# A change to a kernel

A Trainium2 kernel in Tile. Each change is traced through the code before it is run; then its result is given, and at the end why.

## The inputs

From the reference program:

~~~python
D_MODEL = 1024
BATCH = 1
SEQ = 1024
DEPTH = 2
MEM_LEN = 256
N_MIXERS = 4
GROUP_WIDTH = D_MODEL // N_MIXERS
HEAD_DIM = 64
GROUP_HEADS = GROUP_WIDTH // HEAD_DIM
Q_BLOCK = 128
RET_CHUNK = 128
RET_THETA = 10000.0
CONV_WIDTH = 4
LRU_C = 8.0
RWKV_W_RANK = 64
RWKV_A_RANK = 64
RWKV_V_RANK = 32
RWKV_G_RANK = 128
RWKV_GN_EPS = 64e-5
XATTN_HEADS = 4
XATTN_HEAD_DIM = D_MODEL // XATTN_HEADS
D_FF = 4 * D_MODEL
NORM_EPS = 1e-6
FOX_WIDTH = 3 * GROUP_WIDTH + GROUP_HEADS
LRU_WIDTH = 2 * GROUP_WIDTH
RWKV_WIDTH = 3 * GROUP_WIDTH + RWKV_W_RANK + RWKV_A_RANK + RWKV_G_RANK
RET_WIDTH = 4 * GROUP_WIDTH
FOX_OFF = 0
LRU_OFF = FOX_OFF + FOX_WIDTH
RWKV_OFF = LRU_OFF + LRU_WIDTH
RET_OFF = RWKV_OFF + RWKV_WIDTH
IN_WIDTH = RET_OFF + RET_WIDTH
kernel_name = 'hybrid_parallel_heads_decoder'
F32 = jnp.float32
~~~

The reference program's inputs, by name, type and shape:

~~~text
x: float32 [1, 1024, 1024]
mem: float32 [1, 256, 1024]
norm_mix_pre: float32 [2, 1024]
norm_mix_post: float32 [2, 1024]
norm_xa_pre: float32 [2, 1024]
norm_xa_post: float32 [2, 1024]
norm_mem: float32 [2, 1024]
norm_mlp_pre: float32 [2, 1024]
norm_mlp_post: float32 [2, 1024]
w_in: float32 [2, 1024, 3332]
w_out: float32 [2, 1024, 1024]
fox_f_bias: float32 [2, 4]
lru_conv_w: float32 [2, 4, 256]
lru_conv_b: float32 [2, 256]
lru_ra_w: float32 [2, 4, 64, 64]
lru_ra_b: float32 [2, 256]
lru_ri_w: float32 [2, 4, 64, 64]
lru_ri_b: float32 [2, 256]
lru_lambda: float32 [2, 256]
rwkv_mu: float32 [2, 1024]
rwkv_w0: float32 [2, 256]
rwkv_w2: float32 [2, 64, 256]
rwkv_a0: float32 [2, 256]
rwkv_a2: float32 [2, 64, 256]
rwkv_g2: float32 [2, 128, 256]
rwkv_k_k: float32 [2, 256]
rwkv_k_a: float32 [2, 256]
rwkv_r_k: float32 [2, 4, 64]
rwkv_gn_w: float32 [2, 256]
rwkv_gn_b: float32 [2, 256]
rwkv_v0: float32 [1, 256]
rwkv_v1: float32 [1, 256, 32]
rwkv_v2: float32 [1, 32, 256]
ret_gn_w: float32 [2, 256]
xa_wq: float32 [2, 1024, 1024]
xa_wk: float32 [2, 1024, 1024]
xa_wv: float32 [2, 1024, 1024]
xa_wo: float32 [2, 1024, 1024]
mlp_w1: float32 [2, 1024, 4096]
mlp_w2: float32 [2, 4096, 1024]
~~~

## The kernel

This version passes the check below. Parts that the changes do not touch are left out, as marked.

~~~python
from contextlib import ExitStack
import concourse.bass as bass
import concourse.tile as tile
from concourse import mybir
F32 = mybir.dt.float32
F32R = mybir.dt.float32r
BF16 = mybir.dt.bfloat16
AF = mybir.ActivationFunctionType
ALU = mybir.AluOpType
AX = mybir.AxisListType
PSUM = bass.MemoryType.PSUM
DRAM = bass.MemoryType.DRAM
D = 1024
S = 1024
MEM = 256
L = 2
G = 256
FF = 4096
EPS = 1e-6
GN_EPS = 64e-5
NT = S // 128
PP = {}
LAG = 2
N0, N1, LRU_N, RET0 = 3, 3, 3, 20
def _pp_layout():
    off = 0
    for name, n in (
        ("mu", 8), ("w0", 2), ("a0", 2), ("k_k", 2), ("k_a", 2), ("r_k", 2), ("v0", 2),
        ("conv_w", 8), ("conv_b", 2), ("ra_b", 2), ("ri_b", 2), ("lam", 2), ("ret_w", 2),
        ("gn_w", 4), ("gn_b", 4), ("f_b", 4),
    ):
        PP[name] = (off, n)
        off += n
    return off
NPP = _pp_layout()
def seq(*gens):
    for g in gens:
        yield from g
def alternate(*gens):
    gens = list(gens)
    while gens:
        gens = [g for g in gens if next(g, gens) is not gens]
        yield
class Kern:
    def __init__(self, ctx, tc, I, out):
        self.tc = tc
        self.nc = tc.nc
        self.I = I
        self.out = out
        pool = lambda name, **kw: ctx.enter_context(tc.tile_pool(name=name, **kw))
        self.cst = pool("cst", bufs=1)
        self.sm = pool("sm", bufs=2)
        self.big = pool("big", bufs=1)
        self.ps = pool("ps", bufs=1, space=PSUM)
        self.dr = pool("dr", bufs=1, space=DRAM)
        self.n = 0
        self.regctx = None
        self.nb = {"h": 16, "r": 16, "wr": 2, "wh": 5, "wl": 5, "x": 2, "xs": 2, "g": 2}
        self.npb = {"d": 2, "u": 4, "r": 2}
    def nm(self, s):
        self.n += 1
        return f"{s}_{self.n}"
    def open_region(self, name):
        if self.regctx is not None:
            self.regctx.close()
        self.regctx = ExitStack()
        self.reg = self.regctx.enter_context(self.tc.tile_pool(name=self.nm("reg" + name), bufs=1, reuse_waits="tile"))
    def slot(self, tag, shape=(128, 1024), dtype=F32, name="t"):
        return (self.reg if tag == "r" else self.big).tile(list(shape), dtype, name=self.nm(name), tag=tag, bufs=self.nb[tag])
    def psum(self, tag, shape=(128, 512), name="p"):
        full = self.ps.tile([128, 512], F32, name=self.nm(name), tag="ps_" + tag, bufs=self.npb[tag])
        n = 1
        for s in shape[1:]:
            n *= s
        ap = full[0:shape[0], 0:n]
        if len(shape) == 3:
            ap = ap.rearrange("p (a b) -> p a b", a=shape[1])
        elif len(shape) == 4:
            ap = ap.rearrange("p (a b c) -> p a b c", a=shape[1], b=shape[2])
        return ap
    def small(self, shape, tag, bufs=2):
        return self.sm.tile(list(shape), F32, name=self.nm(tag), tag=tag, bufs=bufs)
    def dram(self, shape, name):
        return self.dr.tile(list(shape), F32, name=self.nm(name), tag=self.nm("d" + name))
    def dma(self, out, in_):
        return self.nc.sync.dma_start(out, in_)
    def consts(self):
        nc = self.nc
        self.ident = self.cst.tile([128, 128], F32, name="ident")
        self.dma(self.ident, self.I["ident"])
        self.identb = self.cst.tile([128, 128], BF16, name="identb")
# ... lines 92 to 94 left out
        self.cmaskb = self.cst.tile([128, 128], BF16, name="cmaskb")
        nc.vector.tensor_copy(self.cmaskb, cm)
        self.neghalf = self.cst.tile([128, 16], F32, name="neghalf")
        nc.vector.memset(self.neghalf, -0.5)
        self.pp = self.cst.tile([128, L, NPP], F32, name="pp")
        self.dma(self.pp, self.I["pp"].rearrange("l p n -> p l n"))
        self.pd = self.cst.tile([128, L, 24], F32, name="pd")
        pp, pd = self.pp, self.pd
        def col(name):
            o, n = PP[name]
            return pp[:, :, o:o + n]
        for i, name in enumerate(("w0", "a0", "v0", "ra_b", "ri_b", "ret_w")):
            nc.vector.tensor_scalar(pd[:, :, 2 * i:2 * i + 2], col(name), 0.5, None, ALU.mult)
        nc.vector.tensor_scalar(pd[:, :, 12:14], col("k_a"), -1.0, 1.0, ALU.mult, ALU.add)
# ... lines 109 to 111 left out
        nc.scalar.activation(t, lam, AF.Abs)
        nc.scalar.activation(t, t, AF.Exp, scale=-1.0)
        nc.scalar.activation(t, t, AF.Ln, bias=1.0)
        m = self.small([128, L, 2], "lam1", 1)
# ... lines 116 to 118 left out
    def par(self, l, name, i, rows=slice(0, 128)):
        o, n = PP[name]
        return self.pp[rows, l, o + i:o + i + 1]
    def half(self, l, name, i):
        o = 2 * ("w0", "a0", "v0", "ra_b", "ri_b", "ret_w").index(name)
        return self.pd[:, l, o + i:o + i + 1]
    def split(self, h, lo, src):
        self.nc.scalar.copy(h, src)
        self.nc.vector.tensor_tensor(lo, src, h, ALU.subtract)
    def wunit(self, src, n=1024, tags=("wh", "wl")):
        raw = self.slot("wr", name="wraw")
        self.dma(raw[:, 0:n], src)
        h = self.slot(tags[0], dtype=F32R, name="wh")
        lo = self.slot(tags[1], dtype=F32R, name="wl")
        self.split(h[:, 0:n], lo[:, 0:n], raw[:, 0:n])
        return h, lo
    def mm3(self, ps, wh, wl, xh, xl, first, last):
        mm = self.nc.tensor.matmul
        mm(ps, wh, xl, start=first, stop=False)
        mm(ps, wh, xh, start=False, stop=False)
        mm(ps, wl, xh, start=False, stop=last)
    def dense_fm_y(self, units, hT, evac, ahead=3, paired=0):
        units = list(units)
        n = len(units) - paired
        ws = [self.wunit(u) for _, u in units[0:ahead]]
        for i, half in [(i, h) for i in range(n) for h in (0, 1)] + [(i, h) for h in (0, 1) for i in range(n, n + paired)]:
            if half == 0 and i + ahead < len(units):
                ws.append(self.wunit(units[i + ahead][1]))
            wh, wl = (w.rearrange("p (k c) -> p k c", k=8) for w in ws[i])
            ps = self.psum("d")
            for k in range(8):
                xh, xl = hT[half][k // 2]
                self.mm3(ps, wh[:, k], wl[:, k], xh[:, k % 2], xl[:, k % 2], k == 0, k == 7)
                if k < 7:
                    yield
            evac(units[i][0], half, ps)
            yield
    def mm3m(self, ps, xh, xl, wh, wl, first, last):
        mm = self.nc.tensor.matmul
        mm(ps, xl, wh, start=first, stop=False)
        mm(ps, xh, wh, start=False, stop=False)
        mm(ps, xh, wl, start=False, stop=last)
    def dense_fm(self, units, hT, evac, group=4, halves=(0, 1), ws=None):
        units = list(units)
        for g0 in range(0, len(units), group):
            if ws is None or g0:
                ws = [self.wunit(u) for _, u in units[g0:g0 + group]]
            for half in halves:
                for j, (m, _) in enumerate(units[g0:g0 + group]):
                    wh, wl = (w.rearrange("p (k c) -> p k c", k=8) for w in ws[j])
                    ps = self.psum("d")
                    for k in range(8):
                        xh, xl = hT[half][k // 2]
                        self.mm3(ps, wh[:, k], wl[:, k], xh[:, k % 2], xl[:, k % 2], k == 0, k == 7)
                    evac(m, half, ps)
        return ws
    def rstd(self, ss, n, eps, k=1, ph=""):
        nc = self.nc
        t = self.small([128, max(k, 1)], "rs0" + ph, 3)
        nc.gpsimd.tensor_scalar(t[:, 0:k], ss, 1.0 / n, eps, ALU.mult, ALU.add)
        r = self.small([128, max(k, 1)], "rs1" + ph, 3)
        nc.gpsimd.tensor_tensor(r[:, 0:k], t[:, 0:k], self.neghalf[:, 0:k], ALU.pow)
        return r[:, 0:k]
    def gain(self, l, i):
        g = self.slot("g", name="gain")
        self.dma(g, self.I["gains"][l, i:i + 1, :].partition_broadcast(128))
        return g
    def new_hT(self, tag):
        r = []
        for half in range(2):
            r.append([
                tuple(self.slot(tag, (128, 2, 512), F32R, name="hT") for _ in range(2))
                for _ in range(4)
            ])
        return r
    def hT_half(self, tag):
        return [
            tuple(self.slot(tag, (128, 2, 512), F32R, name="hT") for _ in range(2))
            for _ in range(4)
        ]
    def scaled(self, x, g):
        nc = self.nc
        xs = self.slot("xs", name="xsn")
        ss = self.small([128, 1], "ssn", 3)
        nc.scalar.activation(xs, x, AF.Square, accum_out=ss)
        r = self.rstd(ss, D, EPS)
        nc.vector.scalar_tensor_tensor(xs, x, r, g, ALU.mult, ALU.mult)
        return xs
    def turn(self, xs, dst, c0, pst="u"):
        nc = self.nc
        for b in range(2):
            pt = self.psum(pst, (128, 4, 128), "pt")
            for j in range(4):
                k = 4 * b + j
                nc.tensor.transpose(pt[:, j, :], xs[:, k * 128:(k + 1) * 128], self.ident)
            for j in range(2):
                h, lo = dst(2 * b + j)
                self.split(h[:, :, c0:c0 + 128], lo[:, :, c0:c0 + 128], pt[:, 2 * j:2 * j + 2, :])
    def pre_norm(self, x, g, dst, c0):
        self.turn(self.scaled(x, g), dst, c0)
    def post_norm(self, ya, yb, x, g, pst="u"):
        nc = self.nc
        V = nc.vector
# ... lines 222 to 228 left out
        for y, sl in ((ya, slice(0, 512)), (yb, slice(512, 1024))):
            V.tensor_tensor(y, y, g[:, sl], ALU.mult)
            V.scalar_tensor_tensor(x[:, sl], y, r, x[:, sl], ALU.mult, ALU.add)
    def turn_late(self, late, dst, tag, pst="u"):
        xs, tt = late.pop(0)
        half, c0 = tt // 4, (tt % 4) * 128
        if tt % 4 == 0:
            dst[half] = self.hT_half(tag)
        self.turn(xs, lambda kp: dst[half][kp], c0, pst)
    def load_x(self, xd, tt):
        x = self.slot("x", name="x")
        self.dma(x, xd[tt])
        return x
    def out_proj(self, w, src, gpost, gpre, xin, xout, tw, tag, dst):
        ws = [[], []]
        def weights(n):
            for kp in range(4):
                u = self.wunit(w[n, kp], tags=("wh", "wl") if n == 0 else (tw, tw))
                ws[n].append(tuple(t.rearrange("p (k c) -> p k c", k=2) for t in u))
        weights(0)
        gp = gn = None
        late = []
        for half in range(2):
            ops, y0 = [], []
            for n in range(2):
                for j in range(4):
                    tt = 4 * half + j
                    if n == 0:
# ... lines 257 to 261 left out
                        self.split(mh, ml, raw)
                        ops.append((mh, ml))
                    elif ws[1] == []:
                        weights(1)
                        gp = self.gain(*gpost)
                        gn = self.gain(*gpre)
                    mh, ml = ops[j]
                    ps = self.psum("d" if n else "u")
                    for k in range(8):
                        wh, wl = ws[n][k // 2]
                        self.mm3m(ps, mh[:, k], ml[:, k], wh[:, k % 2], wl[:, k % 2], k == 0, k == 7)
                        if k < 7:
                            yield
                    if n == 0:
                        y0.append(ps)
                    else:
                        x = self.load_x(xin, tt)
                        self.post_norm(y0[j], ps, x, gp, "r")
                        self.dma(xout[tt], x)
                        late.append((self.scaled(x, gn), tt))
                    if len(late) > 2 or late and n == 0:
                        self.turn_late(late, dst, tag, "r")
                    yield
        while late:
            self.turn_late(late, dst, tag, "r")
    def first_norm(self):
        gn = self.gain(0, 0)
        xin = self.xd[0]
        dst = [None, None]
        for tt in range(NT):
            half, c0 = tt // 4, (tt % 4) * 128
            if tt % 4 == 0:
                dst[half] = self.hT_half("h")
            x = self.load_x(xin, tt)
            self.pre_norm(x, gn, lambda kp: dst[half][kp], c0)
        return dst
    def spill(self, dst, half, ps, st, scale=1.0):
        nc = self.nc
        if half == 0:
            st[0] = self.slot("xs", name="spl")
        nc.scalar.activation(st[0][:, 512 * half:512 * half + 512], ps, AF.Copy, scale=scale)
        if half == 1:
            self.dma(dst, st[0])
    def w_in_fm(self, l, units, hT, dsts, scale=1.0):
        nc = self.nc
        W = self.I["w_fm"]
        def evac(m, half, ps):
            st = self.slot("xs", (128, 512), name="spl")
            nc.scalar.activation(st, ps, AF.Copy, scale=scale)
            self.dma(dsts[m][:, 512 * half:512 * half + 512], st)
        yield from self.dense_fm_y([(i, W[l, m]) for i, m in enumerate(units)], hT, evac)
    def w_in_tm(self, hT, w, dst):
        nc = self.nc
        ws = [self.wunit(w[kp]) for kp in range(4)]
        ws = [tuple(t.rearrange("p (k c) -> p k c", k=2) for t in u) for u in ws]
        for tt in range(NT):
            half, c0 = tt // 4, (tt % 4) * 128
            ps = self.psum("d")
            for k in range(8):
                xh, xl = hT[half][k // 2]
                wh, wl = ws[k // 2]
                self.mm3m(ps, xh[:, k % 2, c0:c0 + 128], xl[:, k % 2, c0:c0 + 128], wh[:, k % 2], wl[:, k % 2],
                          k == 0, k == 7)
                if k < 7:
                    yield
            st = self.slot("xs", (128, 512), name="spt")
            nc.scalar.copy(st, ps)
            self.dma(dst[tt], st)
            yield
    def w_in_vf(self, l, hT, dst):
        nc = self.nc
        W = self.I["w_vf"]
        ws = []
        for k0, n in ((0, 3), (3, 3), (6, 2)):
            h, lo = self.wunit(W[l, :, k0 * 260:(k0 + n) * 260], n * 260)
            for j in range(n):
                ws.append((h[:, j * 260:(j + 1) * 260], lo[:, j * 260:(j + 1) * 260]))
        for tt in range(NT):
            half, c0 = tt // 4, (tt % 4) * 128
            ps = self.psum("d", (128, 260))
            for k in range(8):
                xh, xl = hT[half][k // 2]
                wh, wl = ws[k]
                self.mm3m(ps, xh[:, k % 2, c0:c0 + 128], xl[:, k % 2, c0:c0 + 128], wh, wl, k == 0, k == 7)
                if k % 2:
                    yield
            st = self.slot("xs", (128, 260), name="spt")
            nc.scalar.copy(st, ps)
            self.dma(dst[tt], st)
            yield
    def q(self, shape=(128, 2, 256), name="rq", dtype=F32):
        return self.reg.tile(list(shape), dtype, name=self.nm(name), tag="q", bufs=32)
    def rwkv_setup(self, l, proj, vout, vfirst, mixd):
        st = dict(l=l, proj=proj, vout=vout, vfirst=vfirst, mixd=mixd)
        halo = self.small([128, 8, 1], f"halo{l}", 1)
        self.nc.vector.memset(halo, 0.0)
        M = self.small([128, 2, 64], "M", 2)
        self.nc.vector.memset(M, 0.0)
        c = self.q((128, 512), "rwc")
        self.dma(c, self.I["rwkc"][:, 0:512])
        sc = self.q((128, 288), "rws")
        self.dma(sc, self.I["rwkc"][:, 512:800])
        w = self.q((128, 512), "rww")
        self.dma(w, self.I["rw_w"][l, :, 0:512])
        st.update(halo=halo, M=M, msk=c[:, 0:128], bon=c[:, 128:256],
                  sel=c[0:4, 256:512].rearrange("p (a b) -> p a b", a=2), scm=sc[:, 0:256], m16=sc[:, 256:288],
                  w2a2=w[:, 0:256], g2=w[:, 256:512])
        if l > 0:
            v = self.q((128, 320), "rwv")
            self.dma(v, self.I["rw_w"][l, :, 512:832])
            st.update(v1=v[:, 0:64].rearrange("p (a b) -> p a b", a=2), v2=v[0:32, 64:320])
        return st
    def rwkv_prep(self, st, qr, o):
        nc = self.nc
        V, A, P, T = nc.vector, nc.scalar, nc.gpsimd, nc.tensor
# ... lines 377 to 381 left out
        R = self.q
        BON = st["bon"]
        o["qr"] = qr
        def shifted(i, E):
# ... lines 386 to 389 left out
            for ct in range(2):
                A.activation(d[:, ct], raw[:, ct], AF.Copy, scale=self.pd[:, l, 16 + 2 * i + ct:17 + 2 * i + ct])
                A.activation(raw[:, ct], raw[:, ct], AF.Copy, scale=self.par(l, "mu", 2 * i + ct))
            E.tensor_tensor(d[:, :, 1:256], d[:, :, 1:256], raw[:, :, 0:255], ALU.add)
            hl = halo[:, 2 * i:2 * i + 2, :]
# ... lines 395 to 399 left out
        A.activation(wg[0:64, 0], wg[0:64, 0], AF.Tanh)
        A.activation(wg[:, 1], wg[:, 1], AF.Tanh, scale=0.5)
        V.tensor_scalar(wg[:, 1], wg[:, 1], 0.5, 0.5, ALU.mult, ALU.add)
        k = shifted(1, V)
# ... lines 404 to 407 left out
        for ct in range(2):
            T.matmul(pu[:, ct], st["w2a2"][0:64, ct * 128:ct * 128 + 128], wg[0:64, 0], start=True, stop=True)
            A.activation(ld[:, ct], pu[:, ct], AF.Tanh, bias=self.half(l, "w0", ct), scale=0.5)
        c1 = -0.5 * float(2.718281828459045 ** -0.5)
        V.tensor_scalar(c2(ld), c2(ld), c1, c1, ALU.mult, ALU.add)
# ... lines 413 to 415 left out
        A.activation(c2(Pt), c2(cum), AF.Exp)
        A.activation(c2(cum), c2(cum), AF.Exp, scale=-1.0)
        Pinv = cum
        pend = self.small([128, 2, 4], "pend", 3)
# ... lines 420 to 424 left out
        for ct in range(2):
            T.matmul(pu[:, ct], st["w2a2"][64:128, ct * 128:ct * 128 + 128], wg[64:128, 0], start=True, stop=True)
            A.activation(a[:, ct], pu[:, ct], AF.Tanh, bias=self.half(l, "a0", ct), scale=0.5)
        V.tensor_scalar(c2(a), c2(a), 0.5, 0.5, ALU.mult, ALU.add)
        yield
# ... lines 430 to 436 left out
        for ct in range(2):
            A.activation(kk2[:, ct], k[:, ct], AF.Square, scale=self.par(l, "k_k", ct))
        yield
        pss = self.psum("u", (128, 2, 4))
# ... lines 441 to 466 left out
        AR = [R((128, 4, 2, 64), name="AR") for _ in range(2)]
        BK = [R((128, 4, 2, 64), name="BK") for _ in range(2)]
        V.tensor_tensor(c2(a), c2(kn), c2(a), ALU.mult)
        for ct in range(2):
            V.scalar_tensor_tensor(AR[ct][:, :, 0, 1:64], ch(Pt[:, ct])[:, :, 0:63], -1.0, ch(kn[:, ct])[:, :, 1:64],
                                   ALU.mult, ALU.mult)
            A.activation(AR[ct][:, :, 0, 0:1], ch(kn[:, ct])[:, :, 0:1], AF.Copy, scale=-1.0)
            for h in range(2):
                rs = slice(64 * h, 64 * h + 64)
# ... lines 476 to 501 left out
        X = [R((128, 4, 128), name="X") for _ in range(2)]
# ... lines 503 to 541 left out
    def rwkv_solve(self, st, o):
        nc = self.nc
        V, A, P, T = nc.vector, nc.scalar, nc.gpsimd, nc.tensor
        R = self.q
        Aa, td, qr = o["Aa"], o["td"], o["qr"]
        B = R((32, 2, 16, 16), name="Tb")
# ... lines 548 to 550 left out
        W = [R((128, 2, 2, 2, 64), name="W") for _ in range(2)]
# ... lines 552 to 650 left out
    def rwkv_chain(self, st, o):
        nc = self.nc
        V, A, P, T = nc.vector, nc.scalar, nc.gpsimd, nc.tensor
        AR, Ar, X, Rs, W, AkV, pend = (o[n] for n in ("AR", "Ar", "X", "Rs", "W", "AkV", "pend"))
        M = st["M"]
        heads = [(ct, h, slice(64 * h, 64 * h + 64)) for ct in range(2) for h in range(2)]
        for c in range(4):
# ... lines 658 to 661 left out
            MP = self.small([128, 2, 64], "MP", 1)
            P.tensor_tensor(MP, M, pend[:, :, c:c + 1].to_broadcast([128, 2, 64]), ALU.mult)
            Z = self.small([128, 2, 64], "Z", 2)
# ... lines 665 to 683 left out
            M = st["M"] = Mn
            yield
    def rwkv_out(self, st, o):
        nc = self.nc
        V, A, P, T = nc.vector, nc.scalar, nc.gpsimd, nc.tensor
        l, qr = st["l"], o["qr"]
        c2 = lambda ap: ap.rearrange("p a b -> p (a b)")
        Y = o["AkV"]
# ... lines 692 to 717 left out
    def lru(self, l, proj, mixd):
        nc = self.nc
        V, A, P, T = nc.vector, nc.scalar, nc.gpsimd, nc.tensor
        wt = self.small([128, 2, 2, 64], "lrw", 1)
        self.dma(wt.rearrange("p a b c -> p (a b c)"), self.I["lru_w"][l])
        for ct in range(2):
            xb = self.slot("x", name="lxb")
            self.dma(xb, proj[ct])
            xc = self.slot("x", name="lxc")
            th = self.slot("g", name="lth")
            ti = self.slot("g", name="lti")
            cw = lambda j: self.par(l, "conv_w", 2 * j + ct)
            V.tensor_scalar(xc, xb, cw(3), self.par(l, "conv_b", ct), ALU.mult, ALU.add)
            for j in range(3):
                s = 3 - j
                V.scalar_tensor_tensor(xc[:, s:S], xb[:, 0:S - s], cw(j), xc[:, s:S], ALU.mult, ALU.add)
                yield
            yb = xb
            self.dma(yb, proj[2 + ct])
            for half in range(2):
                sl = slice(512 * half, 512 * half + 512)
                for gate, dst, b in ((0, th, "ra_b"), (1, ti, "ri_b")):
                    pg = self.psum("u")
                    for h in range(2):
                        rs = slice(64 * h, 64 * h + 64)
                        T.matmul(pg[rs], wt[rs, gate, ct], xc[rs, sl], start=True, stop=True)
                    A.activation(dst[:, sl], pg, AF.Tanh, bias=self.half(l, b, ct), scale=0.5)
                    yield
            m2 = self.pd[:, l, 14 + ct:15 + ct]
            A.activation(th, th, AF.Tanh, bias=m2, scale=m2)
            V.scalar_tensor_tensor(ti, ti, 1.0, xc, ALU.add, ALU.mult)
            yield
            rc = xc
            yield
            V.tensor_scalar(rc, th, 1.0, None, ALU.add)
            for qd in range(4):
                V.reciprocal(rc[:, 256 * qd:256 * qd + 256], rc[:, 256 * qd:256 * qd + 256])
            A.activation(th, th, AF.Sqrt)
            yield
            P.tensor_tensor(th, th, rc, ALU.mult)
            P.tensor_tensor(ti, ti, th, ALU.mult)
            yield
            V.tensor_scalar(rc, rc, 2.0, -1.0, ALU.mult, ALU.add)
            hs = th
            yield
            V.tensor_tensor_scan(hs, rc, ti, 0.0, ALU.mult, ALU.add)
            gq = ti
            yield
            A.activation(gq, yb, AF.Square)
            V.tensor_scalar(gq, gq, 0.044715, 1.0, ALU.mult, ALU.add)
            P.tensor_tensor(gq, gq, yb, ALU.mult)
            yield
            A.activation(gq, gq, AF.Tanh, scale=0.7978845608028654)
            yield
            V.scalar_tensor_tensor(gq, gq, 1.0, yb, ALU.add, ALU.mult)
            V.scalar_tensor_tensor(hs, hs, 0.5, gq, ALU.mult, ALU.mult)
            self.dma(mixd[1][ct], hs)
            yield
    def ret(self, l, tmq, tmv, mixd):
        nc = self.nc
        V, A, P, T = nc.vector, nc.scalar, nc.gpsimd, nc.tensor
        H = lambda shape=(128, 512), name="re": self.q(shape, name)
# ... lines 780 to 793 left out
        def rotate(tt):
# ... lines 795 to 807 left out
            P.tensor_tensor(hd(kz), hd(x[:, 256:512]), zeta.unsqueeze(2).to_broadcast([128, 4, 64]), ALU.mult)
            A.activation(sg, g, AF.Tanh, scale=0.5)
            V.scalar_tensor_tensor(sg, sg, 1.0, g, ALU.add, ALU.mult)
            pt = self.psum("r", (128, 4, 128))
# ... lines 812 to 845 left out
                                               ALU.mult, ALU.add)
            A.copy(xs[:, 256:512], po)
            A.activation(xs[:, 0:256], po, AF.Square)
            yield
        def finish(tt, x, vg, xc, xs, qk):
            if tt % 4 == 0:
                out[0] = [H((128, 512), name="ost") for _ in range(2)]
            ost = out[0]
            y, sg = xs[:, 256:512], xc[:, 256:512]
            ss = self.small([128, 4], "ress", 2)
            V.tensor_reduce(ss, hd(xs[:, 0:256]), AX.X, ALU.add)
            r = self.rstd(ss, 64, EPS, 4, "t")
            V.tensor_tensor(hd(y), hd(y), r.unsqueeze(2).to_broadcast([128, 4, 64]), ALU.mult)
            P.tensor_tensor(y, y, sg, ALU.mult)
            py = self.psum("r", (128, 2, 128))
            for ct in range(2):
                T.transpose(py[:, ct], y[:, 128 * ct:128 * ct + 128], self.ident)
                A.activation(ost[ct][:, (tt % 4) * 128:(tt % 4) * 128 + 128], py[:, ct], AF.Copy,
                             scale=self.half(l, "ret_w", ct))
            if tt % 4 == 3:
                t0 = 512 * (tt // 4)
                for ct in range(2):
                    self.dma(mixd[3][ct][:, t0:t0 + 512], ost[ct])
        st = {}
        for tt in range(NT + 2):
            if tt < NT:
                st[tt] = rotate(tt)
                yield
            if 0 <= tt - 1 < NT:
                yield from retain(tt - 1, *st[tt - 1])
            if tt >= 2:
                finish(tt - 2, *st.pop(tt - 2))
                yield
    def fox_gates(self, l, vfd):
        nc = self.nc
        V, A, P, T = nc.vector, nc.scalar, nc.gpsimd, nc.tensor
        f = self.small([128, 8, 4], "fz", 1)
        for tt in range(NT):
            self.dma(f[:, tt], vfd[tt][:, 256:260])
        o, _ = PP["f_b"]
        V.tensor_tensor(f, f, self.pp[:, l, o:o + 4].unsqueeze(1).to_broadcast([128, 8, 4]), ALU.add)
        e = self.small([128, 8, 4], "fe", 1)
        A.activation(e, f, AF.Abs)
        A.activation(e, e, AF.Exp, scale=-1.0)
        A.activation(e, e, AF.Ln, bias=1.0)
        V.tensor_scalar(f, f, 0.0, None, ALU.min)
        V.tensor_tensor(f, f, e, ALU.subtract)
        lf = self.slot("x", (4, 1024), name="lf")
        for b in range(2):
            pf = self.psum("u", (4, 512))
            for j in range(4):
                T.transpose(pf[:, 128 * j:128 * j + 128], f[:, 4 * b + j], self.ident)
            A.copy(lf[:, 512 * b:512 * b + 512], pf)
        one = self.small([4, 1], "fone", 1)
        P.memset(one, 1.0)
        cum = self.slot("x", (4, 1024), name="cum")
        V.tensor_tensor_scan(cum, one.to_broadcast([4, 1024]), lf, 0.0, ALU.mult, ALU.add)
        c2 = [self.slot("g", (4, 1024), F32R, name="cs") for _ in range(2)]
        self.split(c2[0], c2[1], cum)
        cd = [self.dram([4, 1024], "cd") for _ in range(2)]
        for i in range(2):
            self.dma(cd[i], c2[i].bitcast(F32))
        return cd
    def fox(self, l, qkd, vfd, cd, mixd):
        nc = self.nc
        V, A, P, T = nc.vector, nc.scalar, nc.gpsimd, nc.tensor
        n = [0]
        def H(shape=(128, 1024), dtype=F32, name="fo"):
            n[0] += 1
            return self.slot("xgxg"[n[0] - 16] if 16 <= n[0] < 20 else "h", shape, dtype, name=name)
        f32 = lambda ap: ap.bitcast(F32)
        vt = []
        for k0 in (0, 3, 6):
            v = H((128, 3, 4, 65))
            P.memset(v, 1.0)
            for j in range(min(3, NT - k0)):
                self.dma(v[:, j, :, 0:64], vfd[k0 + j][:, 0:256].rearrange("p (h d) -> p h d", h=4))
            vt.append(v)
        def load(h):
            ct, rows = h // 2, slice(64 * (h % 2), 64 * (h % 2) + 64)
            lo, hi = slice(0, 64), slice(64, 128)
            q1, q2, k1, k2 = (H(dtype=F32R) for _ in range(4))
            for r in (lo, hi):
                self.dma(f32(q1[r]), qkd[ct][rows])
            A.copy(q2, f32(q1))
            V.tensor_tensor(q1[hi], f32(q1[hi]), q2[hi], ALU.subtract)
            A.copy(q1[lo], f32(q1[lo]))
            P.memset(f32(q2[64:97]), -1.0)
            P.memset(f32(q2[64:65]), 0.0)
            for r in (lo, hi):
                self.dma(f32(k1[r]), qkd[2 + ct][rows])
            self.dma(f32(k2[lo]), qkd[2 + ct][rows])
            A.copy(k1, f32(k1))
            V.tensor_tensor(k2[lo], f32(k2[lo]), k1[lo], ALU.subtract)
            P.memset(f32(k2[64:97]), 0.0)
            P.memset(f32(k2[64:67]), 1.0)
            P.memset(f32(k2[96:97]), 1.0)
            for i in range(2):
                self.dma(f32(q2[65 + i:66 + i]), cd[i][h:h + 1])
                self.dma(f32(k2[67 + i:68 + i]), cd[i][h:h + 1])
            qk[h] = q1, q2, k1, k2
            yield
        def row_max(h, b):
            q1, q2, k1, k2 = qk[h]
            mc = self.small([128, 4], "fmc", 3)
            for j in range(4):
# ... lines 952 to 954 left out
                for bb in range(b + 1):
# ... lines 956 to 961 left out
                    if last:
                        T.matmul(ps[:, n - 128:n], self.identb, self.cmaskb, start=False, stop=True)
                    V.tensor_reduce(mc[:, j:j + 1] if b == 0 else mx[:, bb:bb + 1], ps, AX.X, ALU.max, negate=True)
                if b == 1:
                    V.tensor_tensor(mc[:, j:j + 1], mx[:, 0:1], mx[:, 1:2], ALU.min)
# ... lines 967 to 974 left out
        def values(ct, b):
            ot = self.q((128, 4, 2, 64), name="fot")
            for hh in range(2):
# ... lines 978 to 980 left out
                for kt in range(4 * b + 4):
                    pT.append(self.q((128, 512), name="fpt"))
                    q0 = max(0, 128 * kt - 512 * b)
                    ps = self.psum("u", (128, 512))
# ... lines 985 to 1010 left out
        for h in (0, 1):
            yield from load(h)
        yield "kv"
        for h in (2, 3):
            yield from load(h)
        rm = [[row_max(h, b) for b in range(2)] for h in range(4)]
        yield from seq(*rm[0], *rm[1])
        yield from alternate(seq(values(0, 0), values(0, 1)), seq(*rm[2], *rm[3]))
        yield from seq(values(1, 0), values(1, 1))
    def mem_kv(self, l, kd, vd):
        nc = self.nc
        V, A, P, T = nc.vector, nc.scalar, nc.gpsimd, nc.tensor
        gm = self.slot("xs", name="gain")
        self.dma(gm, self.I["gains"][l, 6:7, :].partition_broadcast(128))
        mT = [tuple(self.slot(tag, (128, 4, 256), F32R, name="mT") for tag in "xg") for _ in range(2)]
        for mt in range(2):
            x = self.slot("wr", name="mem")
            self.dma(x, self.I["mem"][128 * mt:128 * mt + 128])
            self.pre_norm(x, gm, lambda kp: tuple(t[:, 2 * (kp % 2):2 * (kp % 2) + 2, :] for t in mT[kp // 2]),
                          128 * mt)
        yield
        ws = [self.wunit(self.I["xa_wk"][l, m]) for m in range(3)]
        for m in range(8):
            if m + 3 < 8:
                ws.append(self.wunit(self.I["xa_wk"][l, m + 3]))
            wh, wl = (w.rearrange("p (k c) -> p k c", k=8) for w in ws[m])
            ps = self.psum("d", (128, 256))
            for k in range(8):
                xh, xl = mT[k // 4]
                self.mm3(ps, wh[:, k], wl[:, k], xh[:, k % 4], xl[:, k % 4], k == 0, k == 7)
                if k % 2:
                    yield
            st = self.slot("xs", (128, 256), name="kst")
            A.copy(st, ps)
            self.dma(kd[m // 4][:, m % 4], st)
        for n in range(2):
            ws = [self.wunit(self.I["xa_wv"][l, n, kp]) for kp in range(4)]
            ws = [tuple(t.rearrange("p (k c) -> p k c", k=2) for t in u) for u in ws]
            for mt in range(2):
                ps = self.psum("d")
                for k in range(8):
                    xh, xl = mT[k // 4]
                    wh, wl = ws[k // 2]
                    sl = slice(128 * mt, 128 * mt + 128)
                    self.mm3m(ps, xh[:, k % 4, sl], xl[:, k % 4, sl], wh[:, k % 2], wl[:, k % 2], k == 0, k == 7)
                    yield
                st = self.slot("xs", (128, 512), name="vst")
                A.copy(st, ps)
                self.dma(vd[mt][:, 512 * n:512 * n + 512], st)
    def xattn(self, l, hT, kv, od, after):
        nc = self.nc
        V, A, P, T = nc.vector, nc.scalar, nc.gpsimd, nc.tensor
        q = [None] * 4
        def evac(m, half, ps):
            h = m // 2
            if q[h] is None:
                q[h] = [[self.slot("h", (128, 2, 512), F32R, name="xq") for _ in range(2)] for _ in range(2)]
            qh, ql = (t[:, m % 2] for t in q[h][half])
            A.activation(qh, ps, AF.Copy, scale=1.0 / 16)
            V.scalar_tensor_tensor(ql, ps, 1.0 / 16, qh, ALU.mult, ALU.subtract)
        def memory(h):
            raw = self.slot("wr", (128, 2, 2, 256), name="kvraw")
            self.dma(raw[:, 0], kv[0][h // 2][:, 2 * (h % 2):2 * (h % 2) + 2])
            for mt in range(2):
                self.dma(raw[:, 1, mt], kv[1][mt][:, 256 * h:256 * h + 256])
            m = [self.slot("h", (128, 2, 2, 256), F32R, name="kvm") for _ in range(2)]
            self.split(m[0], m[1], raw)
            return m
# ... lines 1079 to 1096 left out
        def turn(tp, p, ph, pl):
            pt = self.psum("u", (128, 2, 2, 128))
            for j in range(2):
                for mt in range(2):
                    T.transpose(pt[:, mt, j], p[:, j, 128 * mt:128 * mt + 128], self.ident)
            sl = slice(256 * tp, 256 * tp + 256)
            self.split(ph[:, :, sl], pl[:, :, sl], pt.rearrange("p m j t -> p m (j t)"))
        def values(h, half, m, ph, pl):
            for j in range(2):
                ps = self.psum("r")
                c = slice(128 * j, 128 * j + 128)
                for mt in range(2):
                    self.mm3(ps, m[0][:, 1, mt, c], m[1][:, 1, mt, c], ph[:, mt], pl[:, mt], mt == 0, mt == 1)
                st = self.slot("xs", (128, 512), name="xo")
                A.copy(st, ps)
                self.dma(od[h][j][:, 512 * half:512 * half + 512], st)
        units = [(m, self.I["xa_wq"][l, m]) for m in range(8)]
        fill = self.dense_fm_y(units, hT, evac, paired=2)
        for _ in range(32):
            next(fill)
        m = [memory(0)] + [None] * 3
        steps = [(h, half, tp) for h in range(4) for half in range(2) for tp in range(2)]
        p, pT = {}, {}
        for k in range(len(steps) + 2):
            n = 8 if k < 8 or k >= 12 else 4
            if k < len(steps):
                h, half, tp = steps[k]
                p[k] = scores(h, half, tp, m[h])
                if k % 4 == 1 and h < 3:
                    m[h + 1] = memory(h + 1)
            for _ in range(n // 2):
                next(fill, None)
            if 1 <= k <= len(steps):
                h, half, tp = steps[k - 1]
                if tp == 0:
                    pT[h, half] = [self.slot("h", (128, 2, 512), F32R, name="xpT") for _ in range(2)]
                turn(tp, p.pop(k - 1), *pT[h, half])
            if k >= 2 and steps[k - 2][2] == 1:
                h, half, tp = steps[k - 2]
                values(h, half, m[h], *pT.pop((h, half)))
            if k == 15:
                for _ in fill:
                    pass
                fill = after
            for _ in range(n - n // 2):
                next(fill, None)
    def mlp(self, l, hT, gpost, gpre, xin, xout, last):
        nc = self.nc
        V, A, P, T = nc.vector, nc.scalar, nc.gpsimd, nc.tensor
        acc = [self.slot("r", name="acc") for _ in range(NT)]
        nblk = FF // 512
        dst, late = [None, None], []
        for b in range(nblk):
            hid = [None] * 4
            def evac(m, half, ps):
                if half == 0:
                    hid[m] = tuple(self.slot("r", dtype=F32R, name="hid") for _ in range(2))
                hh, ll = hid[m]
                sl = slice(512 * half, 512 * half + 512)
                t = self.slot("xs", (128, 2, 512), name="hr")
                A.activation(t[:, 0], ps, AF.Relu)
                V.scalar_tensor_tensor(t[:, 1], ps, 0.0, t[:, 0], ALU.max, ALU.mult)
                self.split(hh[:, sl], ll[:, sl], t[:, 1])
            self.dense_fm([(m, self.I["mlp_w1"][l, 4 * b + m]) for m in range(4)], hT, evac)
            ws = [self.wunit(self.I["mlp_w2"][l, 4 * b + m]) for m in range(4)]
            if b == nblk - 1:
                gp = self.gain(*gpost)
                gn = None if last else self.gain(*gpre)
            for tt in range(NT):
                half, c0 = tt // 4, (tt % 4) * 128
                for n in range(2):
                    ps = self.psum("d")
                    cs = slice(512 * n, 512 * n + 512)
                    for m in range(4):
                        hh, ll = hid[m]
                        wh, wl = ws[m]
                        sl = slice(128 * tt, 128 * tt + 128)
                        self.mm3m(ps, hh[:, sl], ll[:, sl], wh[:, cs], wl[:, cs], m == 0, m == 3)
                    if b == 0:
                        A.copy(acc[tt][:, cs], ps)
                    else:
                        V.tensor_tensor(acc[tt][:, cs], ps, acc[tt][:, cs], ALU.add)
                if b == nblk - 1:
# ... lines 1180 to 1182 left out
                    if not last:
                        late.append((self.scaled(x, gn), tt))
                        if tt >= LAG:
                            self.turn_late(late, dst, "h")
        while late:
            self.turn_late(late, dst, "h")
        return dst
    def run(self, nl=L, upto=99):
        I = self.I
        tiles = lambda ap: [ap[128 * t:128 * t + 128] for t in range(NT)]
        self.consts()
        self.xd = [tiles(I["x"])] + [[self.dram([128, D], "x") for _ in range(NT)] for _ in range(3 * L - 1)]
        self.xd.append(tiles(self.out))
        self.open_region("k")
        hT = self.first_norm()
        vfirst = None
        for l in range(nl):
            hT = self.layer(l, hT, vfirst)
            vfirst = self.vout
        self.regctx.close()
    def layer(self, l, hT, vfirst):
        I = self.I
        last = l == L - 1
        pj = [self.dram([128, S], "pj") for _ in range(16)]
        mixd = [self.dram([2, 128, S], "mx") for _ in range(4)]
        tq = [self.dram([128, 512], "tq") for _ in range(NT)]
        tv = [self.dram([128, 512], "tv") for _ in range(NT)]
        vf = [self.dram([128, 260], "vf") for _ in range(NT)]
        vout = [self.dram([128, S], "vo") for _ in range(2)]
        self.vout = vout
        self.open_region("m")
        def weave(chains, fill, n):
            chains = [c for c in chains]
            while chains:
                chains = [c for c in chains if next(c, self) is not self]
                for _ in range(n):
                    next(fill, None)
        def dense():
            yield from self.w_in_fm(l, range(12, 16), hT, pj[12:16])
            lru = self.lru(l, pj[12:16], mixd)
            for g in (self.w_in_fm(l, range(8, 10), hT, pj[8:10], 0.125), self.w_in_fm(l, range(10, 12), hT, pj[10:12]),
                      self.w_in_vf(l, hT, vf)):
                for i, _ in enumerate(g):
                    if i % LRU_N == 0:
                        next(lru, None)
                    yield
            for _ in lru:
                yield
            cd = self.fox_gates(l, vf)
            mem = self.mem_kv(l, *kv)
            next(mem)
            yield
            yield from self.w_in_tm(hT, I["w_ret"][l, 1], tv)
            for i, _ in enumerate(self.w_in_tm(hT, I["w_ret"][l, 0], tq)):
                tm[0] = i
                yield
            for x in self.fox(l, pj[8:12], vf, cd, mixd):
                yield
                if x == "kv":
                    yield from mem
        def ret():
            while tm[0] < RET0:
                yield
            yield from self.ret(l, tq, tv, mixd)
        tm = [0]
        kv = [self.dram([128, 4, 256], "kd") for _ in range(2)], [self.dram([128, D], "vd") for _ in range(2)]
        order = (6, 7, 2, 3, 0, 1, 4, 5)
        first = self.w_in_fm(l, order, hT, [pj[m] for m in order])
        for i in range(16 * 5):
            next(first)
        st = self.rwkv_setup(l, pj, vout, vfirst, mixd)
        fill = seq(first, dense())
        oq = [{} for _ in range(4)]
        weave([seq(self.rwkv_prep(st, 0, oq[0]), self.rwkv_solve(st, oq[0]))], fill, N0)
        for i in range(4):
            ch = [seq(self.rwkv_chain(st, oq[i]), self.rwkv_out(st, oq[i]))]
            if i < 3:
                ch.append(seq(self.rwkv_prep(st, i + 1, oq[i + 1]), self.rwkv_solve(st, oq[i + 1])))
            else:
                ch.append(ret())
            weave(ch, fill, N1)
        for _ in fill:
            pass
        self.open_region("a")
        x = self.xd[3 * l:3 * l + 4]
        od = [self.dram([2, 128, S], "xo") for _ in range(4)]
        hT = [None, None]
        for _ in self.out_proj(I["w_out"][l], mixd, (l, 1), (l, 2), x[0], x[1], "h", "r", hT):
            pass
        hO = [None, None]
        after = self.out_proj(I["xa_wo"][l], od, (l, 3), (l, 4), x[1], x[2], "r", "h", hO)
        self.xattn(l, hT, kv, od, after)
        for _ in after:
            pass
        hT = hO
        return self.mlp(l, hT, (l, 5), None if last else (l + 1, 0), x[2], x[3], last)
def _host(inp):
    import numpy as np
    f = np.float32
    g = {k: np.asarray(v) for k, v in inp.items()}
    A = {}
    A["x"] = np.ascontiguousarray(g["x"][0])
    A["mem"] = np.ascontiguousarray(g["mem"][0])
    A["gains"] = np.stack([g["norm_mix_pre"], g["norm_mix_post"], g["norm_xa_pre"], g["norm_xa_post"],
                           g["norm_mlp_pre"], g["norm_mlp_post"], g["norm_mem"]], axis=1)
    def stat(w):
        l, k, n = w.shape
        return np.ascontiguousarray(
            w.reshape(l, k // 128, 128, n // 128, 128).transpose(0, 3, 2, 1, 4)).reshape(l, n // 128, 128, k)
    def mov(w):
        l, k, n = w.shape
        return np.ascontiguousarray(
            w.reshape(l, k // 256, 2, 128, n // 512, 512).transpose(0, 4, 1, 3, 2, 5)
        ).reshape(l, n // 512, k // 256, 128, 1024)
    w = g["w_in"]
    F, LR, RW, RE = 0, 772, 1284, 2308
    A["w_fm"] = stat(np.concatenate([w[:, :, RW:RW + 1024], w[:, :, 0:512], w[:, :, LR:LR + 512]], axis=2))
    vf = w[:, :, 512:772]
    A["w_vf"] = np.ascontiguousarray(vf.reshape(L, 8, 128, 260).transpose(0, 2, 1, 3)).reshape(L, 128, 2080)
    A["w_ret"] = mov(w[:, :, RE:RE + 1024])
    A["w_out"] = mov(g["w_out"])
    A["xa_wo"] = mov(g["xa_wo"])
# ... lines 1305 to 1316 left out
    lw = np.zeros((L, 128, 2, 2, 64), f)
    for i, nme in enumerate(("lru_ra_w", "lru_ri_w")):
        for h in range(4):
            ct, o = h // 2, 64 * (h % 2)
# ... lines 1321 to 1323 left out
    def put(name, v, l0=0):
        o, n = PP[name]
        v = np.asarray(v)
        pp[l0:, :, o:o + n] = v.reshape(v.shape[0], n, 128).transpose(0, 2, 1)
# ... lines 1328 to 1370 left out
        ps = slice(64 * (h % 2), 64 * (h % 2) + 64)
# ... lines 1372 to 1376 left out
def kernel(**inputs):
    import numpy as np
    import concourse.bacc as bacc
    from concourse.bass_utils import run_bass_kernel_spmd
    arrays = _host(inputs)
    nc = bacc.Bacc("TRN2", target_bir_lowering=False, num_devices=1)
    aps = {k: nc.dram_tensor("in_" + k, v.shape, F32, kind="ExternalInput").ap() for k, v in arrays.items()}
    out = nc.dram_tensor("out", (S, D), F32, kind="ExternalOutput").ap()
    with tile.TileContext(nc) as tc, ExitStack() as ctx:
        Kern(ctx, tc, aps, out).run()
    r = run_bass_kernel_spmd(nc, [{"in_" + k: v for k, v in arrays.items()}], core_ids=[0])
    return np.asarray(r.results[0]["out"]).reshape(1, S, D)
~~~

## The check

Each version is built for the chip and then run in the instruction-level simulator with its race detector on. The run must end, and the outputs must be finite and agree with the reference within bounds. A version can fail by a data race, a semaphore race, a deadlock, NaN or inf, wrong values, a read of memory that it has not written, or a refusal by the build. The simulator fills memory that was never written with NaN and refuses most reads of bytes that still belong to an earlier tile. Tile gives a tile its slot at its first write; tiles of one tag take their slots in the order in which the code first writes them, while other ready work may be reordered; a deadlock over slots is found when the kernel is built.

## Change 1, to the kernel above

~~~diff
--- before.py
+++ after.py
@@ -22,6 +22,7 @@
 PP = {}
 LAG = 2
 N0, N1, LRU_N, RET0 = 3, 3, 3, 20
+SIDE = 6
 def _pp_layout():
     off = 0
     for name, n in (
@@ -302,18 +303,19 @@
         nc.scalar.activation(st[0][:, 512 * half:512 * half + 512], ps, AF.Copy, scale=scale)
         if half == 1:
             self.dma(dst, st[0])
-    def w_in_fm(self, l, units, hT, dsts, scale=1.0):
+    def w_in_fm(self, l, units, hT, dsts):
         nc = self.nc
         W = self.I["w_fm"]
         def evac(m, half, ps):
             st = self.slot("xs", (128, 512), name="spl")
-            nc.scalar.activation(st, ps, AF.Copy, scale=scale)
+            nc.scalar.activation(st, ps, AF.Copy, scale=0.125 if m in (8, 9) else 1.0)
             self.dma(dsts[m][:, 512 * half:512 * half + 512], st)
-        yield from self.dense_fm_y([(i, W[l, m]) for i, m in enumerate(units)], hT, evac)
+        yield from self.dense_fm_y([(m, W[l, m]) for m in units], hT, evac)
     def w_in_tm(self, hT, w, dst):
         nc = self.nc
         ws = [self.wunit(w[kp]) for kp in range(4)]
         ws = [tuple(t.rearrange("p (k c) -> p k c", k=2) for t in u) for u in ws]
+        yield
         for tt in range(NT):
             half, c0 = tt // 4, (tt % 4) * 128
             ps = self.psum("d")
@@ -336,6 +338,7 @@
             h, lo = self.wunit(W[l, :, k0 * 260:(k0 + n) * 260], n * 260)
             for j in range(n):
                 ws.append((h[:, j * 260:(j + 1) * 260], lo[:, j * 260:(j + 1) * 260]))
+        yield
         for tt in range(NT):
             half, c0 = tt // 4, (tt % 4) * 128
             ps = self.psum("d", (128, 260))
@@ -876,7 +879,7 @@
             if tt >= 2:
                 finish(tt - 2, *st.pop(tt - 2))
                 yield
-    def fox_gates(self, l, vfd):
+    def fox_gates(self, l, vfd, cd):
         nc = self.nc
         V, A, P, T = nc.vector, nc.scalar, nc.gpsimd, nc.tensor
         f = self.small([128, 8, 4], "fz", 1)
@@ -890,22 +893,24 @@
         A.activation(e, e, AF.Ln, bias=1.0)
         V.tensor_scalar(f, f, 0.0, None, ALU.min)
         V.tensor_tensor(f, f, e, ALU.subtract)
+        yield
+        yield
         lf = self.slot("x", (4, 1024), name="lf")
         for b in range(2):
             pf = self.psum("u", (4, 512))
             for j in range(4):
                 T.transpose(pf[:, 128 * j:128 * j + 128], f[:, 4 * b + j], self.ident)
             A.copy(lf[:, 512 * b:512 * b + 512], pf)
+        yield
         one = self.small([4, 1], "fone", 1)
         P.memset(one, 1.0)
         cum = self.slot("x", (4, 1024), name="cum")
         V.tensor_tensor_scan(cum, one.to_broadcast([4, 1024]), lf, 0.0, ALU.mult, ALU.add)
         c2 = [self.slot("g", (4, 1024), F32R, name="cs") for _ in range(2)]
         self.split(c2[0], c2[1], cum)
-        cd = [self.dram([4, 1024], "cd") for _ in range(2)]
         for i in range(2):
             self.dma(cd[i], c2[i].bitcast(F32))
-        return cd
+        yield
     def fox(self, l, qkd, vfd, cd, mixd):
         nc = self.nc
         V, A, P, T = nc.vector, nc.scalar, nc.gpsimd, nc.tensor
@@ -1217,41 +1222,49 @@
                 chains = [c for c in chains if next(c, self) is not self]
                 for _ in range(n):
                     next(fill, None)
-        def dense():
-            yield from self.w_in_fm(l, range(12, 16), hT, pj[12:16])
+        def dense(done):
             lru = self.lru(l, pj[12:16], mixd)
-            for g in (self.w_in_fm(l, range(8, 10), hT, pj[8:10], 0.125), self.w_in_fm(l, range(10, 12), hT, pj[10:12]),
-                      self.w_in_vf(l, hT, vf)):
-                for i, _ in enumerate(g):
-                    if i % LRU_N == 0:
-                        next(lru, None)
-                    yield
-            for _ in lru:
+            vfg = self.w_in_vf(l, hT, vf)
+            for i, _ in enumerate(first, done + 1):
+                if i > 16 * 12 and i % LRU_N == 0:
+                    next(lru, None)
+                if i == 16 * 16 - 8:
+                    next(vfg)
                 yield
-            cd = self.fox_gates(l, vf)
+            tvg, tqg = (self.w_in_tm(hT, I["w_ret"][l, i], t) for i, t in ((1, tv), (0, tq)))
+            for i, _ in enumerate(vfg):
+                if i % LRU_N == 0:
+                    next(lru, None)
+                if i == 30:
+                    next(tvg)
+                yield
+            cd = [self.dram([4, 1024], "cd") for _ in range(2)]
             mem = self.mem_kv(l, *kv)
-            next(mem)
-            yield
-            yield from self.w_in_tm(hT, I["w_ret"][l, 1], tv)
-            for i, _ in enumerate(self.w_in_tm(hT, I["w_ret"][l, 0], tq)):
+            side = seq(lru, self.fox_gates(l, vf, cd), mem)
+            for i, _ in enumerate(tvg):
+                if i % SIDE == 0:
+                    next(side)
+                if i == 56:
+                    next(tqg)
+                yield
+            for i, _ in enumerate(tqg):
                 tm[0] = i
                 yield
             for x in self.fox(l, pj[8:12], vf, cd, mixd):
                 yield
                 if x == "kv":
-                    yield from mem
+                    yield from side
         def ret():
             while tm[0] < RET0:
                 yield
             yield from self.ret(l, tq, tv, mixd)
         tm = [0]
         kv = [self.dram([128, 4, 256], "kd") for _ in range(2)], [self.dram([128, D], "vd") for _ in range(2)]
-        order = (6, 7, 2, 3, 0, 1, 4, 5)
-        first = self.w_in_fm(l, order, hT, [pj[m] for m in order])
+        first = self.w_in_fm(l, (6, 7, 2, 3, 0, 1, 4, 5, 12, 13, 14, 15, 8, 9, 10, 11), hT, pj)
         for i in range(16 * 5):
             next(first)
         st = self.rwkv_setup(l, pj, vout, vfirst, mixd)
-        fill = seq(first, dense())
+        fill = dense(16 * 5)
         oq = [{} for _ in range(4)]
         weave([seq(self.rwkv_prep(st, 0, oq[0]), self.rwkv_solve(st, oq[0]))], fill, N0)
         for i in range(4):
~~~

### Trace

1. The hunks in order.
 - `SIDE = 6`: a constant.
 - `w_in_fm`: `m` is now the absolute unit. It indexes `W[l, m]`, `dsts[m]` (the full `pj`) and the scale (0.125 for 8 and 9).
 - `w_in_tm`, `w_in_vf`: a `yield` after the weight loads (tags "wr" 2, "wh" 5, "wl" 5).
 - `fox_gates`: becomes a generator, takes `cd`, four yields.
 - `dense`: a new weave of `first`, `lru`, `vfg`, `tvg`, `tqg`, fox_gates and mem_kv. It touches "wh"/"wl"/"wr", PSUM tag "d" (2), "xs" (2), "x", "g" and "u".
 - `first`: 16 units, and `fill = dense(16 * 5)`.

2. Do units, scales and destinations still match? The old calls gave unit 8 and 9 scale 0.125 with `pj[8:10]`. The new one gives `0.125 if m in (8, 9)` and `dsts[m]` with `dsts = pj`. `dense_fm_y` passes `units[i][0]`, now `m`, to evac, so weight, scale and destination agree for all 16 units. This closes.

3. Is `lru` started after its inputs are written? `dense_fm_y` yields 7+1 times per half, 16 per unit, so `first` yields 256 times. 80 are consumed, and `enumerate(first, done + 1)` runs i = 81..256. Units 12 to 15 are at positions 8 to 11, so their evacuations are traced by i = 192. The guard `i > 16 * 12 and i % LRU_N == 0` first fires at 195. The reads of `proj[ct]` follow the writes, so this closes.

4. How far does `lru` get? Per `ct` it yields 3 (taps), 4 (gates) and 9 (the rest): 16, so 32 in all. The first loop calls it at 195, 198, ..., 255: 21 times. After the first yield, `vfg` yields 5 per tt, so i = 0..39, and multiples of 3 give 14 calls. 35 calls exceed 32, so `lru` is exhausted before `side` starts.

5. Does `next(vfg)` at i = 248 fit? That point ends the last unit's first half; its weight pair is live. The load adds 3 pairs: 4 of 5 "wh" slots. It fits.

6. Does `next(tvg)` at vfg's i = 30 lock? It is traced inside tt = 6. Three vf pairs are live and four tvg pairs are asked for: 7 against 5. tvg's third pair waits for the vf matmuls of tt = 7. Those need PSUM "d" and "xs" slots whose next users are vf itself, because tvg's first `ps` comes only after vfg ends. No tile that vf still needs is queued behind tvg's weights, so the vf matmuls run as other ready work, and the slots come free. This closes.

7. What does `side` trace within the tvg loop? `w_in_tm` gives 8 yields per tt after its first one, so i = 0..63, and `i % SIDE == 0` calls `next(side)` at 0, 6, ..., 60: 11 calls.
 - Calls 1 to 4 (i = 0..18): lru is empty, so these are fox_gates' four yields.
 - Call 5 (i = 24): mem_kv's norm of the memory, up to its first `yield`.
 - Call 6 (i = 30): `ws = [... for m in range(3)]` and, with m = 0, `m + 3 < 8` adds another. Four mem pairs mem0 to mem3, then `ps` of m = 0 and its first two k.
 - Calls 7 to 9 (36, 42, 48): the rest of m = 0's matmuls.
 - Call 10 (i = 54): m = 0 is evacuated, then m = 1 loads mem4 and first writes its own `ps`.
 - i = 56: `next(tqg)` loads four pairs, tqg0 to tqg3.
 - Call 11 (i = 60): m = 1, k = 2 and 3.
 The rest of mem is traced only at `if x == "kv": yield from side`, after the whole `for i, _ in enumerate(tqg)` loop.

8. The first-write order in "wh" (and "wl") is therefore tvg0-3, mem0-4, tqg0-3, mem5 and so on, over 5 slots. In PSUM "d" it is: tvg tiles and m = 0, m = 1's `ps`, tvg tt = 7's, then eight tqg tiles, and only then m = 2's `ps`.

9. Does the tvg part already lock? tvg holds 4 slots and mem0 the fifth. All eight k of m = 0 use only mem0, so m = 0 finishes and mem1 takes that slot. m = 1 can then write its `ps` before tvg tt = 7 does. tvg tt = 7 uses the other "d" slot and finishes, releasing tvg0-3. This part proceeds.

10. And the tqg part? m = 1's remaining matmuls depend on no tqg tile, so even mem1 may be freed. mem2, mem3 and mem4 are then written and hold three slots. Two remain, for tqg0 and tqg1. tqg2 must have a slot released by mem2, mem3 or mem4.
 - mem2 is read only by m = 2's matmuls, which first write m = 2's `ps`.
 - Tiles of one tag are first written in code order, so that write comes after the `ps` tiles of all eight tqg trips.
 - tqg's tt = 0 needs `ws[k // 2]` with k = 4, 5, which is tqg2, before it can be evacuated and leave "d". Its later trips have the same need.
 So tqg2's `scalar.copy` waits for mem2's release, that waits for m = 2's matmuls, those wait for tqg's tt = 0..7 tiles, and those wait for tqg2. The circle is closed.

11. Can reordering break it? "d" has two slots. m = 1's `ps` sits in one, because its evacuation's `st` in "xs" stands behind the eight `spt` tiles of tqg. The other is tqg tt = 0's. Even without the order rule m = 2 has no PSUM slot. mem3 and mem4 are read later still. Running ready work early frees at most mem1, already counted. The "wl" tag has the same count of 5, so it offers no way round.

12. Remaining places. `cd` is made before fox_gates is called, and fox_gates finishes at call 4, before `fox` reads it. `vf` is fully written before fox_gates reads columns 256 to 260. `tm[0] = i` still runs 0 to 63, past `RET0`. These close. Left-out lines (ret, values, row_max, rwkv parts) use no "wh" or "wl" pair in what is printed, and do not bear on the circle.

13. Weighing: mapping, DRAM order and lru progress are sound. The only fault is the slot circle of step 10, which holds on every schedule because it rests on tag order and counts (three mem pairs plus four tqg pairs against five slots). It should be found at build as a deadlock, before any value is computed.

Verdict before the run: it deadlocks (chance of passing: 4 in 100).

### Result

The version deadlocked.

~~~text
DeadlockException: Deadlock detected!
Tile rtz_3332_18525 (needed by I-18526, InstDMACopy from kernel.py::87) is waiting for a slot of tag 'rtz' of pool 'sm' (bufs=1); all of that tag's slots are held by rtz_917_4799.
Tile fo_869_4367 (needed by I-4368, InstMemset from kernel.py::925) is waiting for a slot of tag 'h' of pool 'big' (bufs=16); all of that tag's slots are held by hT_122_263, hT_123_264, hT_124_265, hT_125_266, hT_126_267, hT_127_268, hT_128_269, hT_129_270, hT_86_143, hT_87_144, hT_88_145, hT_89_146, hT_90_147, hT_91_148, hT_92_149, hT_93_150.
Tile fo_1026_5311 (needed by I-5315, InstDMACopy from kernel.py::87) is waiting for a slot of tag 'x' of pool 'big' (bufs=2); all of that tag's slots are held by mT_693_3248, mT_695_3250.
Tile p_790_3869 (needed by I-3870, InstMatmult from kernel.py::159) is waiting for a slot of tag 'ps_d' of pool 'ps' (bufs=2); all of that tag's slots are held by p_748_3656, p_772_3778.
Tile wh_758_3687 (needed by I-3689, InstTensorCopy from kernel.py::127) is waiting for a slot of tag 'wh' of pool 'big' (bufs=5); all of that tag's slots are held by wh_722_3377, wh_725_3383, wh_746_3652, wh_752_3675, wh_755_3681.
Tile wraw_881_4462 (needed by I-4463, InstDMACopy from kernel.py::87) is waiting for a slot of tag 'wr' of pool 'big' (bufs=2); all of that tag's slots are held by wraw_757_3685, wraw_760_3691.
If the tiles on a line above must be live at the same time, raise bufs= for their tag or give some of them another tag.
  line 1398, in kernel: with tile.TileContext(nc) as tc, ExitStack() as ctx:
~~~

## Trying a fix

Step 10 found it. wh_722, wh_725 and wh_746 are mem2 to mem4, wh_752 and wh_755 tqg0 and tqg1; wh_758 is tqg2. p_748 is m = 1's tile. A repair must keep mem_kv's weight loads behind tqg; stopping side after call 5 does so.

~~~diff
--- before.py
+++ after.py
@@ -1243,5 +1243,5 @@
             side = seq(lru, self.fox_gates(l, vf, cd), mem)
             for i, _ in enumerate(tvg):
-                if i % SIDE == 0:
+                if i % SIDE == 0 and i < 5 * SIDE:
                     next(side)
                 if i == 56:
~~~

Side is now called at i = 0, 6, 12, 18 and 24: four fox_gates yields, then the memory norm. tqg's pairs follow tvg's directly, and mem's pairs come at "kv" after all tqg tiles, so no mem pair holds a slot that tqg needs. The mT tiles stay in "x" and "g" until "kv", as in the passing kernel. The risk is a circle in the vfg and tvg overlap or in left-out lines that the first one hid. Chance of passing: 88 in 100.

The patched version passed the check.

The run confirms that stopping `side` after call 5 cures the fault for the check; the patched version was not run on a chip. It gives up the overlap of `mem_kv`'s first weight loads and matmuls with the tvg loop. "A repair must keep mem_kv's weight loads behind tqg" is too strong: tracing the rest of `mem` before `next(tqg)` would also break this circle, though no run tested that.

## Why change 1 failed

The rule, from the statement of Tile under "The check", is that tiles of one tag are first written in code order, each needing a free slot. The build therefore deadlocks when the last reader of a pair that holds a slot waits, here through the order of the PSUM "d" tiles, for work that itself needs that slot. Being traced later is not enough: in step 6 the last readers of the vf pairs are traced behind tvg's weights, and they still run. The first kernel was protected by its single `next(mem)` before both `w_in_tm` passes: mem's weights came only at `"kv"`.

On a chip. The build stops while the instructions are being ordered, so no program exists and nothing reaches a chip.

The trace in hindsight. The trace's verdict was right, and by the real cause. Steps 7, 8 and 10 decided it: eleven `next(side)` calls, mem4 at i = 54, then three mem pairs plus four tqg pairs against five slots. The patched version stops after the fifth call, with the weight pairs otherwise as they were, and passes.

One false phrase stands in step 11: "Even without the order rule m = 2 has no PSUM slot". The reason given there, that m = 1's `st` in "xs" stands behind tqg's `spt` tiles, is itself that order rule applied to another tag.

The result bears out step 9, since neither tvg's pairs nor mem0 and mem1 are among the holders. Step 12's dismissal of ret, values and the rwkv parts rested on left-out lines. No second fault showed.

To carry over. When generators that share a tag are interleaved, list the tag's first writes in traced order. Check that no tile is left holding a slot while its last reader waits, directly or through the order of another tag, for work of another generator that needs more slots than remain.
